# A change to a kernel

A Trainium2 kernel in raw Bass. Each change is traced through the code before it is run; then its result is given, and at the end why.

## The inputs

From the reference program:

~~~python
D_MODEL = 1024
BATCH = 1
SEQ = 256
DEPTH = 2
GRID_W = 64
CTX_LEN = 256
N_MIXERS = 2
N_A = (DEPTH + 1) // 2
N_B = DEPTH // 2
D_MIX = D_MODEL
CHUNK = 128
CM_GROUPS = 8
CM_GROUP_DIM = D_MIX // CM_GROUPS
SSM_GROUP = 16
SSM_GROUPS = D_MIX // SSM_GROUP
SSM_STATE = 64
PEER_HEADS = 8
PEER_KEYS = 128
PEER_EXPERTS = PEER_KEYS * PEER_KEYS
PEER_TOPK = 16
PEER_DKEY = 512
PEER_DHALF = PEER_DKEY // 2
PEER_BLOCK = 128
N_MOD = 6
EPS = 1e-6
CHUNK_2 = 64
QBLOCK = 128
N_A_2 = DEPTH // 2
N_B_2 = DEPTH - N_A_2
FOX_HEADS = 16
FOX_HEAD_DIM = 64
FOX_WIDTH = FOX_HEADS * FOX_HEAD_DIM
MLA_HEADS = 16
MLA_NOPE = 128
MLA_ROPE = 64
MLA_V = 128
KV_LORA = 256
Q_LORA = 768
ROPE_THETA = 10000.0
D_FF = 2816
CONV_W = 3
_drawn_inputs = setup_inputs
def setup_inputs(seed=0):
    out = dict(first_inputs(seed))
    for name, value in second_inputs(seed + 1).items():
        if name != "x":
            out[name + "_2"] = value
    return out
def setup_inputs(seed=0):
    import zlib
    import numpy as np
    out = dict(_drawn_inputs(seed))
    spreads = {}
    factors = {'ctx': 8.0,
     'c_ctx': 8.0,
     'ada_b': 2.832,
     'norm1_g': 7.885,
     'norm2_g': 8.0,
     'final_g': 2.759,
     'cm_ln_g': 8.0,
     'cm_ln_b': 8.0,
     'cm_b_s': 8.0,
     'ssm_lam_re': 8.0,
     'ssm_lam_im': 3.269,
     'ssm_log_step': 4.484,
     'ssm_b_re': 4.671,
     'ssm_b_im': 4.797,
     'ssm_c_re': 4.796,
     'ssm_c_im': 4.724,
     'peer_w_q': 3.276,
     'peer_keys': 3.295,
     'peer_u': 3.658,
     'peer_v': 3.252,
     'fox_norm_2': 8.0,
     'kv_in_norm_2': 8.0,
     'kv_norm_2': 8.0,
     'mla_norm_2': 8.0,
     'q_norm_2': 8.0,
     'ffn_norm_2': 4.926,
     'ffn_conv_b_2': 8.0,
     'final_norm_2': 2.839}
    for name, (base, spread) in spreads.items():
        noise = np.random.default_rng([zlib.crc32(name.encode()), seed]).standard_normal(out[name].shape)
        drawn = base * np.exp(spread * noise) if base else spread * noise
        out[name] = __import__('jax').numpy.asarray(drawn.astype(out[name].dtype))
    for name, factor in factors.items():
        out[name] = (out[name] * factor).astype(out[name].dtype)
    return out
~~~

## The kernel

This version passes the check below. Parts that the changes do not touch are left out, as marked.

~~~python
import math
from contextlib import ExitStack
import numpy as np
import concourse.bass as bass
from concourse import mybir
ALU = mybir.AluOpType
ACT = mybir.ActivationFunctionType
# ... lines 8 to 14 stand in the diff
D = 1024
KT = D // P
SEQ = 256
TOK = 2 * SEQ
DEPTH = 2
N_MOD = 6
EPS = 1e-6
GRID_W = 64
BLK = 2048
COLS = BLK // KT
SLOTS = 4
HEADS, KEYS, TOPK, DHALF = 8, 128, 16, 256
EXPERTS = KEYS * KEYS
RING = 8
# ... lines 29 to 36 left out
D_FF = 2816
FFC = D_FF // 256
# ... lines 39 to 46 left out
C_ID, C_TRI, C_FOX, C_MLA, C_COS, C_SIN, C_IOTA = 0, 128, 512, 896, 1280, 1536, 1792
C_ALL = 1808
C_SUF = C_ALL
class Signal:
    def __init__(self, sem, credit=0):
        self.sem, self.total, self.credit = sem, credit, credit
# ... lines 53 to 56 left out
class Chain:
    def __init__(self, sem):
        self.sem, self.n, self.it, self.per = sem, 0, None, 0
    def link(self, eng, ins):
        self.n += 1
        ins.then_inc(self.sem, 1)
        eng.wait_ge(self.sem, self.n if self.it is None else self.it * self.per + self.n)
# ... lines 64 to 69 left out
class Stage:
    def __init__(self, sync=None, pe=None, act=None, dve=None, pool=None):
        self.sync, self.pe, self.act, self.dve, self.pool = sync, pe, act, dve, pool
def program(nc, t):
    with ExitStack() as ctx:
        def sb(name, shape, dt=F32):
            return ctx.enter_context(nc.sbuf_tensor(name, shape, dt))
        def sem(name):
            return ctx.enter_context(nc.semaphore(name))
# ... lines 79 to 84 left out
        XA = sb("XA", [P, 4, D])
        H = sb("H", [P, 4, D])
        HT = sb("HT", [P, KT, TOK])
        W = sb("W", [P, SLOTS, BLK])
        CON = sb("CON", [P, C_ALL])
        SM = sb("SM", [P, 512])
# ... lines 91 to 93 left out
        WP = sb("WP", [P, 3, 2, BLK], F22)
        XP = sb("XP", [P, 2, KT, SEQ], F22)
        GVP = sb("GVP", [P, 2, 2, SEQ], F22)
        PARTS_END = 6144 + 6 * BLK + 2 * KT * SEQ + 4 * SEQ
        PS = ctx.enter_context(nc.psum_tensor("PS", [P, 8, 512], F32))
# ... lines 99 to 104 left out
        def view(off, *dims):
            n = int(np.prod(dims))
            assert off + n <= 30208
            ap = AR[:, off:off + n]
            if len(dims) == 2:
                return ap.rearrange("p (a b) -> p a b", a=dims[0])
            if len(dims) == 3:
                return ap.rearrange("p (a b c) -> p a b c", a=dims[0], b=dims[1])
            if len(dims) == 4:
                return ap.rearrange("p (a b c d) -> p a b c d", a=dims[0], b=dims[1], c=dims[2])
            return ap
        IDENT = CON[:, C_ID:C_ID + P]
# ... lines 117 to 121 left out
        w_full = [sem(f"w_full{s}") for s in range(SLOTS)]
        w_used = [sem(f"w_used{s}") for s in range(SLOTS)]
        uses = [0] * SLOTS
        sums_taken = Signal(sem("sums_taken"), 64)
        x_ready = Signal(sem("x_ready"))
# ... lines 127 to 129 left out
        n_h = Signal(sem("n_h"))
        n_turned = Signal(sem("n_turned"))
        n_ht = Signal(sem("n_ht"))
# ... lines 133 to 135 left out
        dve = Chain(sem("dve_chain"))
        v, a, g, pe, sp = nc.vector, nc.scalar, nc.gpsimd, nc.tensor, nc.sync
# ... lines 138 to 142 left out
        def load(slot, n, src, cols=BLK):
            sp.wait_ge(w_used[slot], n + 1)
            sp.dma_start(W[:, slot, 0:cols], src).then_inc(w_full[slot], 16)
        def wblock(w, i):
            return w[ds(i, 1)].rearrange("a p c -> (a p) c")
        def apart(eng):
            eng.sem_inc(parted, 1)
# ... lines 150 to 154 left out
        def norm(src, tbs, gain=None, mod=None, dst=None, width=D, junk=None, out_ht=True, ht_off=0, grow=None, keep=False,
                 singly=False, to_ht=True):
            src = src or (lambda tb: XA[:, tb, :])
            dst = dst or (lambda tb: H[:, tb, :])
            n = len(tbs)
            xr = x_ready.total
            x_at = [xr - n + 1 + i if singly else xr for i in range(n)]
            m = 0 if keep else n
            ss, va, sd, hh = n_sumsq.plan(m), n_var.plan(m), n_std.plan(m), n_h.plan(n)
            kt = width // P
            halves = (kt + 3) // 4
            tu, ht = n_turned.plan(n * halves), n_ht.plan(n * halves)
# ... lines 167 to 170 left out
            def sync():
                if not singly:
                    sp.wait_ge(x_ready.sem, xr)
                if hh and not own_row:
                    sp.wait_ge(n_h.sem, hh)
                sp.dma_start(grow, row(gain)).then_inc(gain_sig.sem, 16)
            def act_():
                if not singly:
                    a.wait_ge(x_ready.sem, xr)
                if hh:
                    a.wait_ge(n_h.sem, hh)
# ... lines 182 to 194 stand in the diff
                    for q in range(halves):
                        m = min(4, kt - 4 * q)
                        a.wait_ge(n_turned.sem, tu + i * halves + q + 1)
# ... lines 198 to 206 stand in the diff
                        sc = AR[:, scale:scale + D]
# ... lines 208 to 213 stand in the diff
                    one = v.scalar_tensor_tensor(dst(tb), src(tb), RSTD[:, i:i + 1], mul, ALU.mult, ALU.mult)
                    if mod:
                        dve.link(v, one)
                        one = v.tensor_tensor(dst(tb), dst(tb), AR[:, mod[i][0]:mod[i][0] + D], ALU.add)
                    one.then_inc(n_h.sem, 1)
            def pe_():
                if not out_ht:
                    return
                for i, tb in enumerate(tbs):
                    pe.wait_ge(n_h.sem, hh + i + 1)
                    for q in range(halves):
                        b = i * halves + q
                        if b >= 4:
                            pe.wait_ge(n_ht.sem, ht + b - 3)
                        elif ht:
                            pe.wait_ge(n_ht.sem, ht)
                        m = min(4, kt - 4 * q)
                        for k in range(m):
                            mm = pe.transpose(PS[:, 4 + b % 4, k * P:(k + 1) * P],
                                              dst(tb)[:, (4 * q + k) * P:(4 * q + k + 1) * P], IDENT)
                        mm.then_inc(n_turned.sem, 1)
            if not out_ht:
                n_turned.total -= n * halves
                n_ht.total -= n * halves
            return Stage(sync=sync, pe=pe_ , act=act_, dve=dve_)
        def turn(src, tbs, kt, ready, ready_at, dst):
# ... lines 240 to 242 left out
            def pe_():
                for i, tb in enumerate(tbs):
                    pe.wait_ge(ready, ready_at(i))
                    for q in range(halves):
                        b = i * halves + q
                        pe.wait_ge(n_ht.sem, ht + max(0, b - 3))
# ... lines 249 to 251 left out
                        mm.then_inc(n_turned.sem, 1)
            def act_():
                for i, tb in enumerate(tbs):
                    for q in range(halves):
                        b = i * halves + q
                        a.wait_ge(n_turned.sem, tu + b + 1)
                        a.copy(dst(q, i), PS[:, 4 + b % 4, :].rearrange("p (k t) -> p k t", k=4)).then_inc(n_ht.sem, 1)
# ... lines 259 to 261 left out
        def linear(w, nblk, ntb, lhs, evac, unroll=4, ht_at=None, kt=KT):
            uw = take([nblk // unroll if s < unroll else 0 for s in range(SLOTS)])
# ... lines 264 to 275 left out
            def pe_():
                if ht_at is not None:
                    pe.wait_ge(n_ht.sem, ht_at)
# ... lines 279 to 281 left out
                for tb in range(ntb):
                    for s in range(unroll):
                        if tb == 0:
                            pe.wait_ge(w_full[s], (last + uw[s] + 1) * 16)
# ... lines 286 to 290 left out
                        if tb:
                            mm.then_inc(w_used[s], 1)
# ... lines 293 to 296 left out
            def pe_rounds():
                with pe.Fori(0, last) as r:
                    for s in range(unroll):
                        pe.wait_ge(w_full[s], (r + uw[s] + 1) * 16)
# ... lines 301 to 305 left out
                        mm.then_inc(w_used[s], 1)
            def take_round(eng, r):
                for s in range(unroll):
                    eng.wait_ge(w_used[s], r + uw[s] + 2)
                    for tb in range(ntb):
                        evac(r * unroll + s, tb, bank(s, tb)).then_inc(sums_taken.sem, 1)
            def take_sums(eng):
# ... lines 313 to 315 left out
                for tb in range(ntb):
                    for s in range(unroll):
                        if tb:
                            eng.wait_ge(w_used[s], last + uw[s] + 2)
# ... lines 320 to 323 left out
                    eng.memset(SM[:, 500:501], 0.0).then_inc(x_ready.sem, 1)
            return sync, pe_, take_sums, st + nblk * ntb
        def add_gated(gate_of, ntb, tmp, cols=COLS):
# ... lines 327 to 366 left out
        class Rows:
            def __init__(self, n):
                self.n_th, self.layer, self.grp, self.bank, self.saved = n, n // 3, n % 3, 6 + n % 2, ada_saved
                self.slots = slots = (0, 1) if n else (0, 1, 2, 3)
                i = n % 4
                self.bias, self.stage = HT[0:ADA_LANES, 2 * i:2 * i + 2, 0:COLS], XA[0:ADA_LANES, i // 2, i % 2 * 512:(i % 2 + 1) * 512]
                self.slot_of = [slots[j % len(slots)] for j in range(8)]
                self.n = [use(s) for s in self.slot_of]
                self.kept, self.stored = self.saved.plan(1), mod_stored.plan(64)
                bias_in.plan(16)
# ... lines 377 to 410 left out
        class Norm:
            def __init__(self, layer, which, tbs, banks, ready, row0=0):
                self.ready = ready if isinstance(ready, list) else [ready, ready]
                self.layer, self.which, self.tbs, self.banks, self.row0 = layer, which, tbs, banks, row0
                self.who = 1 if tbs == CTX_TB else 0
                self.rows_in = c_rows_in if (layer, tbs) == (0, CTX_TB) else load_in
                self.li = self.rows_in.plan(32)
                self.ss, self.va, self.sd, self.hh = n_sumsq.plan(2), n_var.plan(2), n_std.plan(2), n_h.plan(2)
                self.tu, self.tk = n_turned.plan(4), sums_taken.plan(4)
                self.ht_at, self.h_at = self.tk + 4, self.hh + 2
            def load(self, eng):
                first = self.which * 3 * D
                rows_ = mod_scr[self.layer, self.who, first:first + 2 * D]
# ... lines 424 to 474 left out
        class Mixer:
            MEAN, NMEAN, VARV, STDV, RV = (SM[:, 24 + 4 * i:28 + 4 * i] for i in range(5))
            IN, OUT = 1.8, 2.0
            def __init__(self, tbs, banks, ht_at, row0=0, ln=None):
                self.tbs, self.banks, self.ht_at, self.row0 = tbs, banks, ht_at, row0
                self.who = 1 if tbs == CTX_TB else 0
                self.n_in = [use(2 + b % 2) for b in range(8)]
                self.ln, self.in_slot = (W[:, 2, :], True) if ln is None else (ln, False)
                self.n_ln, self.n_ws = use(2) if self.in_slot else None, use(3)
                self.n_out = [use(2 + b % 2) for b in range(4)]
                self.tk = sums_taken.plan(20)
                self.sd, self.vd, self.vv, self.mx = sum_done.plan(6), var_done.plan(4), v_done.plan(2), mix_done.plan(4)
                self.md, self.ad = mixed.plan(4), added.plan(4)
                self.tu = n_turned.plan(4)
                self.gate_in = c_gate_in if tbs == CTX_TB else gate_in
                self.li = self.gate_in.plan(16)
                self.mix_row = row0 + 8 * 2 * KT / self.IN + 7
                self.turn_row = self.mix_row + 18
                self.out_row = self.turn_row + 10
                self.end = self.out_row + 4 * 2 * KT / self.OUT
# ... lines 495 to 652 left out
        class Matrices:
            def __init__(self):
                at, small = [0], [0]
                HF = H[:, 0:2, :].rearrange("p t d -> p (t d)")
                def new(*dims):
                    ap = view(at[0], *dims)
                    at[0] += int(np.prod(dims))
                    return ap
                def tiny(*dims):
                    n = int(np.prod(dims))
                    ap = HF[:, small[0]:small[0] + n]
                    small[0] += n
                    assert small[0] <= 2 * D
                    return ap.rearrange("p (a b) -> p a b", a=dims[0]) if len(dims) == 2 else ap.rearrange("p (a b c) -> p a b c", a=dims[0], b=dims[1])
                G_ = GROUPS
                (self.LR, self.LI, self.LOGS, self.STEP, self.E, self.MAG, self.TH, self.K, self.RED, self.SN, self.CS_, self.A_R, self.A_I,
                 self.DEN, self.X1, self.X2, self.CO_R, self.CO_I) = (tiny(1, G_) for _ in range(18))
                self.KS = tiny(2, CG, GDIM)
                self.BR, self.BI, self.CR, self.CI, self.BBR, self.BBI = (new(G_, GDIM) for _ in range(6))
                self.T1, self.T2 = new(G_, GDIM), new(G_, GDIM)
                powers = at[0]
                self.PR, self.PI = new(T8 + 1, G_), new(T8 + 1, G_)
                self.CST = [view(powers + i * 512, 2, CG, 2 * GDIM) for i in range(2)]
                self.INR, self.INI, self.OUTR, self.OUTI = (new(T8, G_) for _ in range(4))
                self.MOUT = [view(18432, 2, CG, T8 * GDIM), view(0, 2, CG, T8 * GDIM)]
                self.MIN = [new(2, CG, T8 * GDIM) for _ in range(2)]
                assert at[0] <= 2 * RING * D
                self.MT = [view(20736, CG, P), view(23296, CG, P)]
                self.a8_done, self.a8_out, self.par_in = (sem("ssm_" + n) for n in ("step_done", "step_out", "par_in"))
                self.fn_done, self.arg_done, self.min_done, self.mout_done = (sem("ssm_" + n) for n in ("functions", "arguments", "min", "mout"))
                self.mt_sums, self.k_sums, self.mt_saved, self.k_saved = (sem("ssm_" + n) for n in ("turned", "lags", "min_saved", "lags_saved"))
                self.mt_out, self.mout_out, self.k_out = (sem("ssm_" + n) for n in ("min_out", "mout_out", "lags_out"))
# ... lines 685 to 738 left out
            def link(ins):
                dve.link(v, ins)
# ... lines 741 to 862 left out
        class Peer:
            UV = view(0, RING, 2 * D)
# ... lines 865 to 870 left out
            HP = P // 2
# ... lines 872 to 887 left out
            def __init__(self, layer, streams, ht_at):
                self.layer, self.streams, self.ht_at = layer, streams, ht_at
                self.heads = HEADS * len(streams)
                self.units = 2 * self.heads
                self.rows = self.units * TOPK
                self.rb = ring_use[0]
                ring_use[0] += self.rows // RING
                self.kb = key_use[0]
                key_use[0] += self.heads // 2
                self.n_q = [(use(0), use(1)) for _ in range(self.heads)] if layer == 0 else None
                self.w_at = list(uses)
                self.uu, self.vu = u_used.plan(self.rows), v_used.plan(self.rows)
                self.qs, self.qm = q_saved.plan(4 * self.heads), q_sums.plan(2 * self.heads)
                self.sm, self.sv = s_sums.plan(self.heads), s_saved.plan(self.heads)
                self.ir, self.tsh, self.ed = ids_ready.plan(self.units), top_shift.plan(self.units), exp_done.plan(self.units)
                self.gd, self.wr, self.dr = gelu_done.plan(self.rows), w_ready.plan(self.rows), diag_ready.plan(self.rows)
                self.gr = gate_ready.plan(self.units)
                self.yt = y_taken.plan(self.units)
# ... lines 906 to 996 left out
            def pe(self, fill, after_first=None):
# ... lines 998 to 1004 left out
                for r in range(self.rows):
# ... lines 1006 to 1015 left out
                    for x in range(2):
                        for half in range(2):
                            c, rows_ = (half + x) % 2, slice(half * self.HP, (half + 1) * self.HP)
# ... lines 1019 to 1155 left out
            def dve(self, fill, tail=iter(())):
# ... lines 1157 to 1162 left out
                for u in range(self.units):
# ... lines 1164 to 1166 left out
                    for k in range(TOPK):
# ... lines 1168 to 1170 left out
                        rows_ = self.UV[:, r % RING, 0:D]
# ... lines 1172 to 1195 left out
        class Ends:
            GAINS = [view(FILL + i * D, D) for i in range(2)]
            JUNK = view(FILL + 2 * D, D)
            def __init__(self, row0):
                self.row0 = row0
                self.xr = x_ready.total - 2
                self.ss, self.va, self.sd, self.hh = n_sumsq.plan(4), n_var.plan(4), n_std.plan(4), n_h.plan(4)
                self.tu, self.ht = n_turned.plan(4), n_ht.plan(4)
# ... lines 1204 to 1247 left out
        XB = SEQ // T8
# ... lines 1249 to 1255 left out
        class States:
            W_RATE, CHUNK = 1.5, 14
            def __init__(self, tbs, banks, turn_banks, state_banks, slm, uc, ucg, ut, v_at, ht_at, row0=0):
                self.tbs, self.banks, self.turn_banks, self.state_banks = tbs, banks, turn_banks, state_banks
                self.slm, self.uc, self.ucg, self.ut, self.v_at, self.ht_at, self.row0 = slm, uc, ucg, ut, v_at, ht_at, row0
                self.who = 1 if tbs == CTX_TB else 0
                self.shared = banks == turn_banks == state_banks
                self.slots = (2, 3, 2, 3) if tbs == CTX_TB else (0, 1, 2, 3)
                self.n_in = [use(s) for s in self.slots]
                self.tk = sums_taken.plan(4) if tbs == CTX_TB else None
                self.in_taken = (sums_taken.sem, self.tk + 4) if tbs == CTX_TB else (in_saved, 4)
                self.uo = u_out[self.who].plan(32)
                self.sl = [slm_in[x].plan(16 * (NCH // len(slm))) if x < len(slm) else None for x in range(2)]
                self.ui = [uc_in[x].plan(16 * (NCH // len(uc))) if x < len(uc) else None for x in range(2)]
                self.cut, self.us, self.ud, self.vs, self.vf, self.vb = (x.plan(NCH) for x in
                                                                        (uc_cut, ut_sums, ut_saved, v_sums, vf_saved, vb_saved))
                self.chunk_row = row0 + 4 * 2 * KT / self.W_RATE + 8
                self.end = self.chunk_row + NCH * self.CHUNK + 4
# ... lines 1274 to 1281 left out
            def load_chunk(self, c):
                ns, nu = len(self.slm), len(self.uc)
                rows_ = u_scr[0 if self.who else SEQ:(0 if self.who else SEQ) + SEQ].rearrange("(k s) d -> k s d", s=T8)
# ... lines 1285 to 1370 left out
            def parts(self, c):
# ... lines 1372 to 1390 left out
            def dve_backward(self, c):
                v.wait_ge(v_sums.sem, self.vs + c + 1)
                for lo, hi, dst in self.v_at(c):
                    for x in range(2):
                        src = self.parts(c)[64:P, :, x, XB - hi:XB - lo][:, :, ::-1]
# ... lines 1396 to 1407 left out
        class ContextScan:
            def __init__(self, states, row0):
                self.states, self.row0 = states, row0
                self.si = step_in.plan(16)
# ... lines 1412 to 1430 left out
        class LagZero:
            A, B, SKIP = XA[0:GDIM, 2, :], XA[0:GDIM, 3, :], H[0:GDIM, 2, :]
            def __init__(self, row0):
                self.row0 = row0
# ... lines 1435 to 1460 left out
        VX = [view(h * (XB + 1) * GROUPS, XB + 1, 2, HALF) for h in range(2)]
# ... lines 1462 to 1476 left out
        class XStates(States):
            SUM_BANKS = (4, 5)
            def parts(self, c):
# ... lines 1480 to 1516 left out
            def load_chunk(self, c):
# ... lines 1518 to 1520 left out
                rows_ = u_scr[SEQ:2 * SEQ].rearrange("(k s) d -> k s d", s=T8)
# ... lines 1522 to 1541 left out
        class Outputs:
            NW, N_D, STEPS = 8, T8 * 16, 4
            def __init__(self, states):
                self.states = states
                self.n_out = [use(s) for _ in range(2) for s in range(4)]
                self.st = sums_taken.plan(NCH + 2 * self.NW)
                self.si = step_in.plan(16)
                self.gi = gate_in.plan(16)
# ... lines 1550 to 1582 left out
            def act_place(self, h, q):
                a.wait_ge(scan, h * (1 + (XB - 1) * self.STEPS) + 1 + (8 * q + 7) * self.STEPS)
                src = VX[h][:, 8 * q:8 * q + 8].rearrange("p k r g -> p r g k")
# ... lines 1586 to 2093 left out
        PIECES = ((0, P), (P, 3 * P))
# ... lines 2095 to 2097 left out
        def fox(ht_at):
# ... lines 2099 to 2112 left out
            ROUNDS = PAIRS // 2
# ... lines 2114 to 2116 left out
            uw = take([ROUNDS, ROUNDS, ROUNDS, 0])
# ... lines 2118 to 2136 left out
            def pe_():
# ... lines 2138 to 2195 left out
                pe.wait_ge(n_ht.sem, ht_at)
# ... lines 2197 to 2209 left out
            def act_():
                def save(r, s):
                    a.wait_ge(w_used[s], r + uw[s] + 2)
                    a.activation(QP[:, s, :], PS[:, s, 0:SEQ], ACT.Copy, scale=FOX_D ** -0.5).then_inc(qk_saved, 1)
                    a.copy(KP[:, s, :], PS[:, s, SEQ:2 * SEQ]).then_inc(qk_saved, 1)
                    if s == 0:
                        a.wait_ge(w_used[2], r + uw[2] + 2)
                        a.copy(VT[:, :, ds(r * COLS, COLS)], PS[:, 2, :].rearrange("p (t c) -> p t c", t=2)).then_inc(v_saved, 1)
# ... lines 2218 to 2226 left out
                def save_turned(r, s):
                    j = r * 2 + s
                    for i in range(2):
                        a.wait_ge(pt_sums, 1 + j * 2 + (i + 1))
                        a.copy(PTB[:, i, :], PS[:, 5 + i, 0:SCORES]).then_inc(pt_saved, 1)
# ... lines 2232 to 2249 left out
            def dve_():
# ... lines 2251 to 2256 left out
                def pair(j, more):
# ... lines 2258 to 2268 left out
                    if more:
# ... lines 2270 to 2286 left out
                dve.link(v, v.scalar_tensor_tensor(LF, ZF, 0.0, AF, ALU.min, ALU.subtract))
                gates(0)
                with v.Fori(0, PAIRS - 1) as j:
                    dve.enter(j, 2)
                    pair(j, True)
                    dve.leave(PAIRS - 1)
                pair(PAIRS - 1, False)
# ... lines 2294 to 2332 stand in the diff
        def ffn(layer, ht_at):
            U = view(0, 4, SEQ + 2)
            CT = view(1040, 4, SEQ)
            SIL = view(2064, 2, SEQ)
# ... lines 2337 to 2345 stand in the diff
            xr = x_ready.total
            names = [f"ffn_gate{layer}", f"ffn_val{layer}", f"ffn_out{layer}"]
            def split_at(s, c):
                base = layer * (3 * FFC + 1)
                if s < 2:
                    return base + s + (2 if isinstance(c, int) and c == 0 else c * 3 + 1)
                return base + (3 * FFC + 1 if isinstance(c, int) and c == FFC - 1 else c * 3 + 6)
            class first:
                @staticmethod
# ... lines 2355 to 2372 stand in the diff
                    sp.wait_ge(split_done, split_at(s, c - 1))
                    sp.dma_start(W[:, s, :], wblock(t[names[s]], c)).then_inc(w_full[s], 16)
                for s in range(2):
                    load(s, uw[s], t[names[s]][1])
                load(2, uw[2], t[names[2]][0])
                sp.wait_ge(x_ready.sem, xr)
                sp.dma_start(CW, t["ffn_conv"][layer]).then_inc(cw_in, 16)
                with sp.Fori(1, FFC - 1) as c:
# ... lines 2381 to 2383 left out
                sp.wait_ge(split_done, split_at(2, FFC - 2))
                sp.dma_start(W[:, 2, :], t[names[2]][FFC - 1]).then_inc(w_full[2], 16)
            def pe_():
                def project(c):
                    for s in range(2):
                        pe.wait_ge(split_done, split_at(s, c))
                        pe.wait_ge(high_done, split_at(s, c))
                        pe.wait_ge(u_saved, 1 + (c + c0) * 8)
                        for m in range(2):
                            for k in range(KT):
                                w = [WP[:, s, x, k * COLS + m * P:k * COLS + (m + 1) * P] for x in range(2)]
                                mm = products(PS[:, 4 + s, m * SEQ:(m + 1) * SEQ], w, [XP[:, x, k, :] for x in range(2)], k == 0, k == KT - 1)
                        mm.then_inc(projected[s], 1)
                def output(c, start, stop):
                    pe.wait_ge(split_done, split_at(2, c))
                    pe.wait_ge(high_done, split_at(2, c))
                    pe.wait_ge(gv_ready, 1 + c0 + c + 1)
                    for tb in range(2):
# ... lines 2402 to 2408 stand in the diff
                    mm.then_inc(w_used[2], 1)
                pe.wait_ge(n_ht.sem, ht_at)
                pe.wait_ge(rows_split, layer + 1)
                pe.wait_ge(sums_taken.sem, st)
                project(0)
                project(1)
                output(0, True, False)
                with pe.Fori(1, FFC - 1) as c:
# ... lines 2417 to 2425 stand in the diff
                    a.wait_ge(conv_done, 1 + c0 + c)
                    for s in range(2):
                        a.wait_ge(projected[s], c + (c0 + 1))
                        for m in range(2):
                            i = s * 2 + m
# ... lines 2431 to 2464 stand in the diff
                v.memset(U[:, :, 0:2], 0.0).then_inc(pad_done, 1)
                v.wait_ge(pad_done, layer + 1)
                v.wait_ge(cw_in, 16 * (layer + 1))
                def chunk(c, more):
                    v.wait_ge(u_saved, 1 + (c + c0) * 8)
# ... lines 2470 to 2476 stand in the diff
                    dve.link(v, last)
                    for i in range(4):
# ... lines 2479 to 2489 stand in the diff
                    dve.leave(FFC - 1)
                chunk(FFC - 1, False)
                for s in range(2):
                    v.sem_inc(w_used[s], FFC - 1)
                for tb in range(2):
                    if tb:
                        v.wait_ge(w_used[2], uw[2] + FFC + 1)
                    else:
                        v.wait_ge(tb_done, layer + 1)
# ... lines 2499 to 2502 left out
                    v.memset(SM[:, 500:501], 0.0).then_inc(x_ready.sem, 1)
            x_ready.plan(2)
            return Stage(sync=sync, pe=pe_, act=act_, dve=dve_)
        KR = view(28160, 2, SEQ)
        QD = lambda tb: H[:, tb, 0:QL]
        CKV = lambda tb: H[:, 2 + tb, 0:KVL]
        def rope(dst, src, t1, t2, done):
            x1, x2 = src[:, 0, :], src[:, 1, :]
# ... lines 2511 to 2516 left out
        def mla_down(ht_at):
            RAW, T1, T2 = view(0, 2, SEQ), view(512, 2, SEQ), view(1024, 2, SEQ)
            n_blk = QL // COLS + 2
            uw = take([2, 1, 1, 1])
# ... lines 2521 to 2526 left out
            def pe_():
                pe.wait_ge(n_ht.sem, ht_at)
                pe.wait_ge(sums_taken.sem, st)
                for b in range(n_blk):
                    s = b % SLOTS
                    pe.wait_ge(w_full[s], (uw[s] + b // SLOTS + 1) * 16)
# ... lines 2533 to 2540 left out
                    mm.then_inc(w_used[s], 1)
            def act_():
                for b in range(n_blk):
                    s = b % SLOTS
                    a.wait_ge(w_used[s], uw[s] + b // SLOTS + 2)
                    sums = PS[:, b, :].rearrange("p (t c) -> p t c", t=2)
                    dst = H[:, 0:2, b * COLS:(b + 1) * COLS] if b < n_blk - 2 else H[:, 2:4, 0:KVL] if b == n_blk - 2 else RAW
                    a.copy(dst, sums).then_inc(saved, 1)
            def dve_():
                v.wait_ge(saved, n_blk)
                rope(KR, RAW, T1, T2, roped)
                v.memset(SM[:, 500:501], 0.0).then_inc(x_ready.sem, 1)
            return Stage(sync=sync, pe=pe_, act=act_, dve=dve_)
        def mla(ht_at):
            G4 = 4
            ROUNDS = MLA_H // G4
# ... lines 2557 to 2569 left out
            uw = take([ROUNDS] * SLOTS)
# ... lines 2571 to 2575 left out
            def sync():
# ... lines 2577 to 2580 left out
                sp.wait_ge(n_ht.sem, ht_at)
                first_chunk[1].sync()
                out_sync()
            def pe_():
                def project(r):
                    for u in range(UNITS):
                        s = min(u, 3)
                        if u <= 3:
                            pe.wait_ge(w_full[s], (r + uw[s] + 1) * 16)
                        pe.wait_ge(p_taken, r * UNITS + max(0, u - 3))
                        bank = PS[:, 4 + u % 4, :]
                        if u < 3:
# ... lines 2593 to 2596 left out
                            mm.then_inc(w_used[s], 1)
# ... lines 2598 to 2637 left out
                pe.wait_ge(n_ht.sem, ht_at)
# ... lines 2639 to 2647 left out
            def act_():
                def save(r):
                    for u in range(UNITS):
                        if u < 3:
                            a.wait_ge(w_used[u], r + (uw[u] + 2))
                        elif u < 6:
                            a.wait_ge(p_sums, r * 3 + (u - 2))
                        else:
                            a.wait_ge(w_used[3], r + (uw[3] + 2))
# ... lines 2657 to 2676 left out
                def save_turned(r):
                    for i in range(G4):
                        a.wait_ge(pt_sums, BY_HEAD + 1 + r * G4 + (i + 1))
                        a.copy(PTB[:, i, :], PS[:, i, 0:SCORES]).then_inc(pt_saved, 1)
                a.wait_ge(n_ht.sem, ht_at)
# ... lines 2682 to 2690 left out
            def dve_():
# ... lines 2692 to 2695 left out
                def four(r, more):
# ... lines 2697 to 2700 left out
                    for i in range(G4):
                        v.wait_ge(s_taken, 1 + BY_HEAD + r * G4 + (i + 1))
                        for q, (lo, hi) in enumerate(PIECES):
# ... lines 2704 to 2707 left out
                    if more:
# ... lines 2709 to 2717 left out
                v.wait_ge(n_h.sem, n_h_at)
                turn_queries(0)
                with v.Fori(0, ROUNDS - 1) as r:
                    dve.enter(r, G4 + 2)
                    four(r, True)
                    dve.leave(ROUNDS - 1)
                four(ROUNDS - 1, False)
                first_chunk[1].dve()
                out_take(v)
            return Stage(sync=sync, pe=pe_, act=act_, dve=dve_)
# ... lines 2728 to 2736 stand in the diff
        stages.append(fox(n_ht.total))
        stages.append(norm(None, range(2), gain=t["ffn_norm"][0], singly=True, to_ht=False))
        stages.append(ffn(0, n_ht.total))
        stages.append(norm(None, range(2), gain=t["kv_in_norm"], ht_off=SEQ, singly=True))
        stages.append(norm(None, range(2), gain=t["mla_norm"], dst=lambda tb: H[:, 2 + tb, :], grow=view(27136, D), keep=True))
        stages.append(mla_down(n_ht.total))
        stages.append(norm(CKV, range(2), gain=t["kv_norm"], width=KVL, dst=CKV, junk=lambda tb: view(2048 + tb * D, KVL), ht_off=SEQ))
        stages.append(norm(QD, range(2), gain=t["q_norm"], width=QL, dst=QD, junk=lambda tb: view(2048 + tb * D, QL)))
        stages.append(mla(n_ht.total))
        stages.append(norm(None, range(2), gain=t["ffn_norm"][1], singly=True, to_ht=False))
        stages.append(ffn(1, n_ht.total))
        stages.append(norm(None, range(2), gain=t["final_norm"], out_ht=False, singly=True))
# ... lines 2749 to 2797 left out
    for at, seen in ((C_FOX, k <= q), (C_MLA, k // 64 <= q // 64)):
# ... lines 2799 to 2835 left out
    half = ROPE // 2
# ... lines 2837 to 2865 left out
~~~

## The check

Each version is built for the chip and then run in the instruction-level simulator with its race detector on. The run must end, and the outputs must be finite and agree with the reference within bounds. A version can fail by a data race, a semaphore race, a deadlock, NaN or inf, wrong values, a read of memory that it has not written, or a refusal by the build. The simulator fills memory that was never written with NaN and refuses most reads of bytes that still belong to an earlier tile. The race detector takes semaphore waits and drains, with what follows from them, as order. Queue order serves between TensorE's matmuls and transposes, except in the row-tile case below; on another engine it does not order a compute instruction's write after an earlier compute instruction's read, whatever the distance. It also counts as data races, when nothing orders them, two engines on one PSUM bank and 32-partition quadrant, reads included; two matmuls from different row tiles of one tiling mode into one bank and quadrant; and two Pool instructions in which different Q7 cores both read or both write the same 16 partitions, the cores being counted from each operand's start partition. A wait on an engine's compute instruction covers its earlier compute instructions. Most reads of SBUF or PSUM bytes last written under another tensor's name are refused, padding included.

## Change 1, to the kernel above

~~~diff
--- before.py
+++ after.py
@@ -8,7 +8,6 @@
 F32 = mybir.dt.float32
 U32 = mybir.dt.uint32
 F22 = mybir.dt.float32r
-HIGH = 0xFFFFF000
 AX_X = mybir.AxisListType.X
 ds = bass.ds
 P = 128
@@ -182,13 +181,22 @@
                 if tu:
                     a.wait_ge(n_turned.sem, tu)
                 stat_tbs = [] if keep else list(enumerate(tbs))
-                for i, tb in stat_tbs:
-                    if singly:
-                        a.wait_ge(x_ready.sem, x_at[i])
+                def square(i, tb):
                     a.activation((junk or dst)(tb), src(tb), ACT.Square, accum_out=SUMSQ[:, i:i + 1]).then_inc(n_sumsq.sem, 1)
-                for i, tb in stat_tbs:
+                def root(i):
                     a.wait_ge(n_var.sem, va + i + 1)
                     a.activation(STD[:, i:i + 1], VAR[:, i:i + 1], ACT.Sqrt).then_inc(n_std.sem, 1)
+                if singly:
+                    a.activation(SM[:, 503:504], IDENT[:, 0:1], ACT.Sqrt)
+                    for i, tb in stat_tbs:
+                        a.wait_ge(x_ready.sem, x_at[i])
+                        square(i, tb)
+                        root(i)
+                else:
+                    for i, tb in stat_tbs:
+                        square(i, tb)
+                    for i, tb in stat_tbs:
+                        root(i)
                 if not out_ht or not to_ht:
                     return
                 for i, tb in enumerate(tbs):
@@ -198,9 +206,12 @@
                         a.copy(HT[:, 4 * q:4 * q + m, ht_off + i * P:ht_off + (i + 1) * P],
                                PS[:, 4 + (i * halves + q) % 4, 0:m * P].rearrange("p (k t) -> p k t", k=m)).then_inc(n_ht.sem, 1)
             def dve_():
-                for i, tb in [] if keep else enumerate(tbs):
+                def variance(i):
                     v.wait_ge(n_sumsq.sem, ss + i + 1)
                     v.tensor_scalar(VAR[:, i:i + 1], SUMSQ[:, i:i + 1], 1.0 / width, EPS, ALU.mult, ALU.add).then_inc(n_var.sem, 1)
+                if not keep and not singly:
+                    for i in range(n):
+                        variance(i)
                 v.wait_ge(gain_sig.sem, gi + 16)
                 if mod:
                     for shift, scale in dict.fromkeys(mod):
@@ -208,6 +219,8 @@
                         dve.link(v, v.scalar_tensor_tensor(sc, sc, 1.0, grow, ALU.add, ALU.mult))
                 for i, tb in enumerate(tbs):
                     if not keep:
+                        if singly:
+                            variance(i)
                         v.wait_ge(n_std.sem, sd + i + 1)
                         dve.link(v, v.reciprocal(RSTD[:, i:i + 1], STD[:, i:i + 1]))
                     mul = AR[:, mod[i][1]:mod[i][1] + D] if mod else grow
@@ -2294,39 +2307,34 @@
                 first_chunk[0].dve()
                 out_take(v)
             return Stage(sync=sync, pe=pe_, act=act_, dve=dve_)
-        def mask(high, src):
-            return v.tensor_scalar(high.bitcast(U32), src.bitcast(U32), HIGH, None, ALU.bitwise_and)
-        def split(parts, src, tmp):
-            dve.link(v, mask(tmp, src))
-            v.tensor_copy(parts[0], tmp)
-            return v.tensor_tensor(parts[1], src, tmp, ALU.subtract)
+        def split(parts, src):
+            dve.link(v, v.tensor_copy(parts[0], src))
+            return v.tensor_tensor(parts[1], src, parts[0], ALU.subtract)
         def products(out, lhs, rhs, start, stop):
             for n, (i, j) in enumerate(((0, 0), (0, 1), (1, 0))):
                 mm = pe.matmul(out, lhs[i], rhs[j], start=(start and n == 0), stop=(stop and n == 2))
             return mm
-        rows_masked, rows_split = sem("ffn_rows_masked"), sem("ffn_rows_split")
+        rows_split = sem("ffn_rows_split")
         class SplitRows:
             PIECES = 4
-            def __init__(self, layer, tmp, turned_at):
-                self.layer, self.tmp, self.turned_at = layer, tmp, turned_at
+            def __init__(self, layer, turned_at, kept_at):
+                self.layer, self.turned_at, self.kept_at = layer, turned_at, kept_at
             @staticmethod
             def place(x, b):
                 tb, q = divmod(b, 2)
                 return XP[:, x, 4 * q:4 * q + 4, tb * P:(tb + 1) * P]
             def dve(self):
                 for b in range(self.PIECES):
-                    v.wait_ge(n_turned.sem, self.turned_at - self.PIECES + b + 1)
-                    mask(self.tmp[:, b, :], PS[:, 4 + b, :]).then_inc(rows_masked, 1)
-                    v.wait_ge(rows_masked, self.PIECES * self.layer + b + 1)
+                    v.wait_ge(n_ht.sem, self.kept_at - self.PIECES + b + 1)
                     one = v.tensor_tensor(self.place(1, b), PS[:, 4 + b, :].rearrange("p (k t) -> p k t", k=4),
-                                          self.tmp[:, b, :].rearrange("p (k t) -> p k t", k=4), ALU.subtract)
+                                          self.place(0, b), ALU.subtract)
                 one.then_inc(rows_split, 1)
             def act(self):
                 for b in range(self.PIECES):
-                    a.wait_ge(rows_masked, self.PIECES * self.layer + b + 1)
-                    a.copy(self.place(0, b), self.tmp[:, b, :].rearrange("p (k t) -> p k t", k=4)).then_inc(n_ht.sem, 1)
+                    a.wait_ge(n_turned.sem, self.turned_at - self.PIECES + b + 1)
+                    a.copy(self.place(0, b), PS[:, 4 + b, :].rearrange("p (k t) -> p k t", k=4)).then_inc(n_ht.sem, 1)
         cw_in, pad_done, cw_ready, silu_done = (sem("ffn_" + n) for n in ("taps_in", "pad", "taps_cut", "silu"))
-        split_done, high_done, masked = sem("ffn_split"), sem("ffn_high"), sem("ffn_masked")
+        split_done, high_done = sem("ffn_split"), sem("ffn_high")
         first_in, projected, tb_done = sem("ffn_first_in"), [sem(f"ffn_projected{s}") for s in range(2)], sem("ffn_tb_done")
         FIRST = [XA[:, 2:4, :].rearrange("p t d -> p (t d)"), H[:, 2:4, :].rearrange("p t d -> p (t d)")]
         u_saved, conv_done, gv_ready = (primed("ffn_" + n) for n in ("u_saved", "conv", "gated"))
@@ -2337,9 +2345,7 @@
             GV = view(2576, 2, SEQ)
             CW = view(3088, FFC, 16)
             CWC = view(3088 + 16 * FFC, 4, 4)
-            GVT = view(4096, 2, SEQ)
-            WT = view(PARTS_END, BLK)
-            rows_ = SplitRows(layer, view(0, 4, 512), n_turned.total)
+            rows_ = SplitRows(layer, n_turned.total, ht_at)
             uw = take([FFC - 1, FFC - 1, FFC, 0])
             c0 = layer * FFC
             st = sums_taken.plan(4)
@@ -2355,18 +2361,17 @@
                 def sync():
                     sp.sem_inc(split_done, 1)
                     sp.sem_inc(high_done, 1)
-                    sp.sem_inc(masked, 1)
                     for s in range(2):
                         sp.dma_start(FIRST[s], t[names[s]][0]).then_inc(first_in, 16)
                 @staticmethod
                 def act():
+                    a.wait_ge(first_in, 32 * (layer + 1))
                     for s in range(2):
                         save_high(s, 0)
                 @staticmethod
                 def dve():
-                    v.wait_ge(first_in, 32 * (layer + 1))
                     for s in range(2):
-                        split_block(s, 0)
+                        save_low(s, 0)
             first_chunk[layer] = first
             def sync():
                 def fetch(s, c):
@@ -2402,7 +2407,7 @@
                         for half in range(2):
                             for k in range(2):
                                 g_ = [GVP[:, x, k, tb * P:(tb + 1) * P] for x in range(2)]
-                                w = [WP[:, 2, x, k * D + half * 512:k * D + (half + 1) * 512] for x in range(2)]
+                                w = [parts_of(2, c)[:, x, k * D + half * 512:k * D + (half + 1) * 512] for x in range(2)]
                                 mm = products(PS[:, tb * 2 + half, :], g_, w, start and k == 0, stop and k == 1)
                         if stop and tb == 0:
                             mm.then_inc(tb_done, 1)
@@ -2417,9 +2422,24 @@
                     project(c + 1)
                     output(c, False, False)
                 output(FFC - 1, False, True)
+            def last_out(s, c):
+                return s == 2 and isinstance(c, int) and c == FFC - 1
+            def block_of(s, c):
+                return FIRST[s] if s < 2 and isinstance(c, int) and c == 0 else W[:, s, :]
+            def parts_of(s, c):
+                return WP[:, 0 if last_out(s, c) else s]
             def save_high(s, c):
-                a.wait_ge(masked, split_at(s, c))
-                a.copy(WP[:, s, 0, :], WT).then_inc(high_done, 1)
+                if s == 2:
+                    a.wait_ge(w_full[s], (c + uw[s] + 1) * 16)
+                    if last_out(s, c):
+                        a.wait_ge(projected[0], c + (c0 + 1))
+                    else:
+                        a.wait_ge(w_used[s], c + (uw[s] + 1))
+                elif not (isinstance(c, int) and c == 0):
+                    a.wait_ge(w_full[s], (c + uw[s]) * 16)
+                    a.wait_ge(projected[s], c + c0)
+                a.wait_ge(high_done, split_at(s, c) - 1)
+                a.copy(parts_of(s, c)[:, 0, :], block_of(s, c)).then_inc(high_done, 1)
             def act_():
                 def chunk(c, more):
                     a.wait_ge(cw_ready, c0 + c + 1)
@@ -2431,34 +2451,26 @@
                             src = PS[:, 4 + s, m * SEQ:(m + 1) * SEQ]
                             a.copy(U[:, i, 2:SEQ + 2], src).then_inc(u_saved, 1)
                             a.activation(CT[:, i, :], src, ACT.Identity, scale=CWC[:, i, 2:3], bias=CWC[:, i, 3:4]).then_inc(u_saved, 1)
-                    if more:
-                        save_high(0, c + 1)
+                        if more:
+                            save_high(s, c + 1)
+                    if not more:
+                        save_high(2, c)
                     a.wait_ge(conv_done, 1 + c0 + c + 1)
                     a.wait_ge(gv_ready, 1 + c0 + c)
                     a.activation(SIL, CT[:, 0:2, :], ACT.Silu).then_inc(silu_done, 1)
                     if more:
-                        save_high(1, c + 1)
-                    save_high(2, c)
+                        save_high(2, c)
                 rows_.act()
                 a.wait_ge(pad_done, layer + 1)
                 with a.Fori(0, FFC - 1) as c:
                     chunk(c, True)
                 chunk(FFC - 1, False)
-            def split_block(s, c):
-                early = s < 2 and isinstance(c, int) and c == 0
-                src = FIRST[s] if early else W[:, s, :]
-                if s == 2:
-                    v.wait_ge(w_full[s], (c + uw[s] + 1) * 16)
-                    v.wait_ge(w_used[s], c + (uw[s] + 1))
-                elif not early:
-                    v.wait_ge(w_full[s], (c + uw[s]) * 16)
-                    v.wait_ge(projected[s], c + c0)
+            def save_low(s, c):
                 n = split_at(s, c)
-                v.wait_ge(high_done, n - 1)
+                v.wait_ge(high_done, n)
                 v.wait_ge(split_done, n - 1)
-                mask(WT, src).then_inc(masked, 1)
-                v.wait_ge(masked, n)
-                v.tensor_tensor(WP[:, s, 1, :], src, WT, ALU.subtract).then_inc(split_done, 1)
+                parts = parts_of(s, c)
+                v.tensor_tensor(parts[:, 1, :], block_of(s, c), parts[:, 0, :], ALU.subtract).then_inc(split_done, 1)
             def dve_():
                 rows_.dve()
                 v.wait_ge(n_ht.sem, ht_at)
@@ -2470,7 +2482,7 @@
                     v.wait_ge(conv_done, 1 + c0 + c)
                     v.tensor_copy(CWC.rearrange("p i j -> p (i j)"), CW[:, ds(c, 1), :].rearrange("p a j -> p (a j)")).then_inc(cw_ready, 1)
                     if more:
-                        split_block(0, c + 1)
+                        save_low(0, c + 1)
                     v.wait_ge(u_saved, 1 + (c + c0) * 8 + 8)
                     for i in range(4):
                         last = v.scalar_tensor_tensor(CT[:, i, :], U[:, i, 1:SEQ + 1], CWC[:, i, 1:2], CT[:, i, :], ALU.mult, ALU.add)
@@ -2479,11 +2491,15 @@
                         last = v.scalar_tensor_tensor(CT[:, i, :], U[:, i, 0:SEQ], CWC[:, i, 0:1], CT[:, i, :], ALU.mult, ALU.add)
                     last.then_inc(conv_done, 1)
                     if more:
-                        split_block(1, c + 1)
-                    split_block(2, c)
+                        save_low(1, c + 1)
+                    else:
+                        save_low(2, c)
                     v.wait_ge(silu_done, c0 + c + 1)
                     dve.link(v, v.tensor_tensor(GV, SIL, CT[:, 2:4, :], ALU.mult))
-                    split([GVP[:, 0], GVP[:, 1]], GV, GVT).then_inc(gv_ready, 1)
+                    v.wait_ge(w_used[2], c + (uw[2] + 1))
+                    split([GVP[:, 0], GVP[:, 1]], GV).then_inc(gv_ready, 1)
+                    if more:
+                        save_low(2, c)
                 with v.Fori(0, FFC - 1) as c:
                     dve.enter(c, 3)
                     chunk(c, True)
@@ -2728,9 +2744,10 @@
         def write_out():
             at, out_done = n_h.total, sem("out_done")
             def sync():
-                sp.wait_ge(n_h.sem, at)
-                sp.dma_start(t["out"].rearrange("(t p) d -> p t d", p=P), H[:, 0:2, :]).then_inc(out_done, 16)
-                sp.wait_ge(out_done, 16)
+                for tb in range(2):
+                    sp.wait_ge(n_h.sem, at - 1 + tb)
+                    sp.dma_start(t["out"][tb * P:(tb + 1) * P, :], H[:, tb, :]).then_inc(out_done, 16)
+                sp.wait_ge(out_done, 32)
             return Stage(sync=sync)
         stages = []
         stages.append(first_block)
~~~

### Trace

1. Hunks in order.
   - The constant `HIGH` goes.
   - `norm.act_`: `square`/`root` helpers. With `singly` the order becomes square 0, root 0, square 1, root 1, after a warm-up Sqrt into `SM[:, 503:504]`.
   - `norm.dve_`: the variance moves into the per-block loop when `singly`.
   - `split` drops the mask and the temporary. `SplitRows` has ACT copy PSUM banks 4–7 to XP high and DVE subtract; `rows_masked` and `masked` go.
   - `first`: ACT waits `first_in`.
   - `output` reads `parts_of(2, c)`. `save_high` reads W or FIRST directly. The last output block goes to `WP[:, 0]`.
   - ACT and DVE `chunk` are reordered, with a new DVE wait on `w_used[2]`.
   - `write_out` becomes two DMAs.

2. Norm, singly. Can ACT and DVE block each other? ACT square(0) raises n_sumsq to ss+1. DVE passes `gain_sig` (SP waits only on the older `hh`), runs variance(0), and n_var reaches va+1. root(0) gives n_std sd+1, DVE writes H block 0, then ACT does block 1. `x_at[1]` comes from the previous stage's DVE code, ahead of all this. No cycle.
   WAR on SUMSQ, VAR, STD and RSTD: columns differ by i, and across norms ACT first waits `n_h.sem, hh`, which covers DVE's earlier reads of SUMSQ and STD, while DVE writes VAR and RSTD only after its waits on ACT's new `n_sumsq` and `n_std` increments. square(1) uses `H[:, 1]` as junk while PE may be transposing `H[:, 0]`; the two are disjoint.

3. The warm-up writes `SM[:, 503:504]` with no increment. Is a repeat unordered? Between two singly norms DVE has waited on later ACT increments (n_std) before it raises n_h, and ACT then waits on n_h, so earlier ACT instructions are covered. The input is IDENT, 0 or 1, whose root is finite. Whether some left-out line uses column 503 cannot be seen.

4. SplitRows. `norm(..., to_ht=False)` still plans 4 n_ht, and `ht_at` is read after it, so `kept_at - 4 + b + 1` counts ACT's copies b = 0..3. ACT waits n_turned for bank 4+b, copies and increments n_ht; DVE then reads bank 4+b. ACT on bank 5 with DVE on bank 4 are different banks. PE's next write to bank 4 follows `pe.wait_ge(rows_split, layer + 1)`.
   ACT no longer waits on DVE before writing XP. Is the old content safe? n_turned follows n_h, hence DVE's earlier work and, through n_std, ACT's own; PE's earlier reads precede its transposes. The subtract has one PSUM operand and shapes [P,4,128] throughout. Closed.

5. Counter arithmetic. FFC = 11, base = 34·layer. Layer 0: SP makes 1; (0,0)=2, (1,0)=3; trip c=0 makes 4, 5, 6; trip c=4 makes 16, 17, 18; trip c=9 makes 31, 32, 33; the last, (2,10), is 34. ACT emits 0, 1, 2 per trip and DVE also 0, 1, 2, so waits of n-1 and n match. In layer 1 the first wait is 35, which only SP's `sem_inc` can bring from 34. No ambiguous increments.

6. The first chunk. ACT waits `first_in` ≥ 32·(layer+1), both DMAs, then copies `FIRST[s]`; DVE's `save_low` waits high_done n, which carries that order. Is ACT's write into `WP[:, s, 0]` now early with respect to attention buffers in the same bytes? Formerly `masked` tied it to DVE. The attention layouts and the place of the ACT call are left out, so overlap cannot be decided. ACT's `save_turned` waits on PE's pt_sums; that DVE's last work precedes the ACT call is presumed here, not shown. No fault is shown.

7. Loop hazards on W and WP.
   - ACT `save_high(0, c+1)` waits w_full (block 1: (uw+1)·16) and `projected[0]` ≥ c+1+c0, that is project(c) done. project(c) had waited split_done for (0,c), so DVE's read of the high part is finished too.
   - For s=2, c ≤ 9: `w_used[2]` ≥ c+uw+1 means output(c-1) done, which had waited split_done (2,c-1).
   - Refilling W waits split_done; DVE's residual had waited high_done, so both readers of W are done.

8. The last output block. `save_high(2, 10)` waits w_full[2] (SP loads it after split_done 33), `projected[0]` ≥ 11+c0, and high_done 33. PE reads `WP[:, 0]` until then only in s=0 of project, whose last use is project(10). DVE's residual goes to the same part and `parts_of(2, 10)` in PE selects it. In PE's Fori, c is a register, so `last_out` is False and `WP[:, 2]` is read, matching the writers. Layer 1's first write of `WP[:, 0]` comes after x_ready, raised behind `w_used[2]` ≥ uw+FFC+1.

9. Deadlock, first trip: ACT evacuates s=0 (project(0) done), makes high 4; DVE makes split 4. ACT evacuates s=1, makes 5; DVE finishes the convolution, raises conv_done, makes 5. ACT SILU; DVE GV, split, gv_ready; ACT makes 6 and DVE split 6. PE runs project(1) at 4 and 5 and output(0) at 6.
   Middle trip c=4: DVE waits `w_used[2]` ≥ 4+uw+1, output(3), which needs split (2,3)=15 from the end of DVE trip 3. Last trip: output(9) needs 33, also from the end of trip 9. SP's fetch order is partly left out, but the order in which split_done grows is the old one. No cycle.

10. GVP and GV. The removed `split_block(2, c)` had carried the `w_used[2]` wait; the added `v.wait_ge(w_used[2], c + (uw[2] + 1))` stands before `split`, so PE's reads of GVP are done. GV of trip c is rewritten after silu_done, and ACT had waited gv_ready of trip c-1. Links per trip: last, GV, tensor_copy = 3, matching `dve.enter(c, 3)`.

11. Values. Is `parts[0]` a rounded number when read back? The Trainium skill's DMA page says a float32r destination always casts, but a float32r source is read as float32; it speaks of DMA. For ACT and DVE writes the skill does not say. If the write rounds, src − high is the exact residue. If it kept all bits the residue would be zero, and precision would rest on the matmul's reading. This is the open risk.

12. write_out: `at - 1` is block 0, `at` is block 1; final norm block 1 writes only `H[:, 1]`. The two DMAs share out_done and the only wait is 32, so both have landed. The slice `t["out"][tb*P:(tb+1)*P]` equals the old layout.

13. Weighing. No certain fault appears. The riskiest new access is the last output block in `WP[:, 0]`, closed by `a.wait_ge(projected[0], c + (c0 + 1))`. Remaining doubts are the float32r rounding and the unprinted attention layout under WP. The forecast is a pass.

Verdict before the run: it passes the check (chance of passing: 77 in 100).

### Result

The version passed the check. It also gave the right result on a Trainium2 chip.

## Why change 1 passed

A near version failed with a data race:

~~~text
RaceCondition: Single-core race (core 0)
WRITE(GVP) without proper synchronization with prior op READ(GVP) which is PE instruction #7944, but this WRITE is only synchronized with PE instructions through #7936.
Prior Instruction I-10345 :  PE Matmult out=[dt.float32@PS_set+512:[[4096, 128], [1, 512]]] in=[dt.float32r@WP_set+10752:[[12288, 128], [1, 512]], dt.float32r@GVP_set:[[1024, 128], [1, 128]]] start_tensor_calc=False stop_tensor_calc=False tile_size=(128, 128) tile_position=(0, 0) 
Current Instruction I-25232 : DVE TensorCopy wait:S[dve_chain]>=R[DVE_tmp_25229] out=[dt.float32r@GVP_set:[[1024, 128], [1, 512]]] in=[dt.float32@AR_set+2576:[[30208, 128], [1, 512]]]  update:S[dve_chain]++1
~~~

From that version to this one:

~~~diff
--- before.py
+++ after.py
@@ -2497,4 +2497,5 @@
                     v.wait_ge(silu_done, c0 + c + 1)
                     dve.link(v, v.tensor_tensor(GV, SIL, CT[:, 2:4, :], ALU.mult))
+                    v.wait_ge(w_used[2], c + (uw[2] + 1))
                     split([GVP[:, 0], GVP[:, 1]], GV).then_inc(gv_ready, 1)
                     if more:
~~~

The place that could most easily have broken is the write of GVP. The old loop called `split_block(2, c)` before `split`, and that call held DVE's wait on `w_used[2]`. The change moves block 2's residual behind `split` (except in the last chunk) and takes the wait out of DVE's block code, so GVP lost its guard. The added `v.wait_ge(w_used[2], c + (uw[2] + 1))` restores it: the last matmul of `output` increments `w_used[2]`, so the wait for trip c means `output(c - 1)` has finished reading GVP.

The near version differs only by that line. Without it, DVE's newest knowledge of PE came through ACT's waits on `projected[1]` (before `u_saved`, and again in `save_high(1, c + 1)`), that is `project(c)`; PE issues `output(c - 1)` after it. The message fits exactly. The matmul reads WP at 10752 = 8192 + 2048 + 512 (s = 2, x = 1, k = 0, half = 1) with GVP at offset 0. That is the eighth matmul of `output`, and 7936 + 8 = 7944, so 7936 is likely the last matmul of `project`. The writer, I-25232, is the tensor_copy inside `split`.

The rule, from the message and the check, is that a write needs a wait covering the earlier read on the other engine. The wait closes no cycle: `output(c - 1)` needs only what DVE finished by the end of trip c - 1.

The trace in hindsight. The forecast was right. Step 10 decided it: it saw that the removed block "had carried the `w_used[2]` wait" and that the added wait stands before `split`; step 9 showed that the wait does not deadlock. The counts recompute: 2 and 3, then 4 to 6, 16 to 18, 31 to 33 and 34 in layer 0, 35 as layer 1's first wait, and three links per trip.

Step 13 ranked the last block in `WP[:, 0]` as riskiest, while the near run points to GVP. Step 6 rested on left-out attention layouts and a presumed order, step 3 partly on unseen uses of column 503. The result settles these for this kernel, and step 11's doubt too: the float32r split gives values within the bounds, in the simulator and on the chip.

To carry over. When a loop's work is reordered and a block that held a wait is moved or removed, list every buffer which that wait also protected and check that each later write still has a wait covering the other engine's last read.
